# A change to a kernel

A Trainium2 kernel in raw Bass. Each change is traced through the code before it is run; then its result is given, and at the end why.

## The inputs

From the reference program:

~~~python
D_MODEL = 1024
BATCH = 1
SEQ = 1024
DEPTH = 2
GROUP_W = D_MODEL // 4
SSM_HEADS = 4
SSM_HEAD_DIM = GROUP_W // SSM_HEADS
SSM_GROUPS = 2
SSM_STATE = 128
SSM_CONV = 4
SSM_CHUNK = 128
SSM_XBC = GROUP_W + 2 * SSM_GROUPS * SSM_STATE
MLA_HEADS = 4
MLA_NOPE = 64
MLA_ROPE = 32
MLA_V = GROUP_W // MLA_HEADS
MLA_Q_RANK = 256
MLA_KV_RANK = 128
RET_HEADS = 4
RET_DK = 64
RET_DV = GROUP_W // RET_HEADS
RET_CHUNK = 128
NSA_HEADS = 4
NSA_DK = 64
NSA_DV = GROUP_W // NSA_HEADS
NSA_CMP_LEN = 32
NSA_CMP_STRIDE = 16
NSA_CMP_HID = 256
NSA_SLC_LEN = 64
NSA_TOPN = 16
NSA_WIN = 512
D_FF = 4 * D_MODEL
Q_BLOCK = 128
ROPE_THETA = 10000.0
EPS = 1e-5
NEG_INF = -1e30
FORCED_SCORE = 1e9
DEEPNORM_ALPHA = (2.0 * DEPTH) ** 0.25
DEEPNORM_BETA = (8.0 * DEPTH) ** -0.25
D_IN = sum(IN_SPLITS)
kernel_name = 'hybrid_ssd_mla_retention_nsa'
~~~

The reference program's inputs, by name, type and shape:

~~~text
x: float32 [1, 1024, 1024]
ln_emb_g: float32 [1024]
ln_emb_b: float32 [1024]
w_in: float32 [2, 1024, 3120]
conv_w: float32 [2, 4, 768]
conv_b: float32 [2, 768]
dt_bias: float32 [2, 4]
a_log: float32 [2, 4]
d_skip: float32 [2, 4]
ssm_norm_g: float32 [2, 256]
q_norm_g: float32 [2, 256]
w_uq: float32 [2, 256, 384]
kv_norm_g: float32 [2, 128]
w_ukv: float32 [2, 128, 512]
cmp_pe_k: float32 [2, 32, 64]
cmp_w1_k: float32 [2, 2048, 256]
cmp_w2_k: float32 [2, 256, 64]
cmp_pe_v: float32 [2, 32, 64]
cmp_w1_v: float32 [2, 2048, 256]
cmp_w2_v: float32 [2, 256, 64]
w_out: float32 [2, 1024, 1024]
ln1_g: float32 [2, 1024]
ln1_b: float32 [2, 1024]
w_mlp1: float32 [2, 1024, 4096]
w_mlp2: float32 [2, 4096, 1024]
ln2_g: float32 [2, 1024]
ln2_b: float32 [2, 1024]
~~~

## The kernel

This version passes the check below. Parts that the changes do not touch are left out, as marked.

~~~python
from collections import namedtuple
from contextlib import ExitStack, contextmanager
import numpy as np
import concourse.bass as bass
from concourse import mybir
F32 = mybir.dt.float32
F32R = mybir.dt.float32r
ACT = mybir.ActivationFunctionType
ALU = mybir.AluOpType
AX = mybir.AxisListType
P = 128
D = 1024
T = 1024
DEPTH = 2
NT = T // P
KT = D // P
GW = D // 4
H = 4
HD = GW // H
STATE = 128
XBC = GW + 2 * 2 * STATE
CONV = 4
QR, KVR, ROPE, NOPE = 256, 128, 32, 64
QD = NOPE + ROPE
# ... lines 25 to 27 left out
EPS = 1e-5
# ... lines 29 to 32 left out
SPLITS = dict(z=GW, xbc=XBC, dt=H, cq=QR, ckv=KVR, kr=ROPE, rq=GW, rk=GW, rv=GW, rg=GW,
              nq=GW, kc=HD, vc=HD, ks=HD, vs=HD, kw=HD, vw=HD, gate=3 * H)
COL = dict(zip(SPLITS, np.cumsum([0] + list(SPLITS.values()))[:-1].tolist()))
D_IN = sum(SPLITS.values())
# ... lines 37 to 49 left out
    scale = HD ** -0.5
# ... lines 51 to 83 left out
def phase(nc, *names):
    first = min(nc.free_semaphores)
    sems = [nc.alloc_semaphore(n, num=first + i) for i, n in enumerate(names)]
    yield namedtuple("Semaphores", names)(*sems)
    nums = [s.num for s in sems]
    assert max(nums) - min(nums) == len(nums) - 1
    nc.all_engine_barrier(sems_to_clear=range(min(nums), max(nums) + 1))
    for s in sems:
        nc.release_semaphore(s)
# ... lines 93 to 99 left out
def tokens(ap, c0, c1):
    return ap.rearrange("(t p) c -> p t c", p=P)[:, :, c0:c1]
# ... lines 102 to 109 left out
def norm_tiles(nc, c, tag):
    sb = lambda n, shape: c.enter_context(nc.sbuf_tensor(f"{tag}_{n}", shape, F32))
# ... lines 112 to 122 left out
            def _(sp):
                for t in range(NT):
                    sp.dma_start(h[:, t, :], x[t * P:(t + 1) * P, :]).then_inc(s.x_loaded, 16)
                sp.dma_start(n.gain[:], gain.partition_broadcast(P)).then_inc(s.gains_loaded, 16)
                sp.dma_start(n.bias[:], bias.partition_broadcast(P)).then_inc(s.gains_loaded, 16)
                load_first_columns(sp, ahead, next_w)
                for t in range(NT):
                    sp.wait_ge(s.normed, t + 1)
                    sp.dma_start(residual[t * P:(t + 1) * P, :], h[:, t, :]).then_inc(s.h_stored, 16)
                sp.wait_ge(s.h_stored, 16 * NT)
# ... lines 133 to 147 left out
                def lows(t):
                    for half in range(2):
                        g = 2 * t + half
                        dve.wait_ge(s.hi_copied, g + 1)
                        part = slice(4 * half, 4 * half + 4)
                        dve.tensor_tensor(lo[:, part, t * P:(t + 1) * P], tr[:, g % 8, :].rearrange("p (k n) -> p k n", k=4),
                                          hi[:, part, t * P:(t + 1) * P].bitcast(F32), ALU.subtract).then_inc(s.lo_copied, 1)
# ... lines 155 to 170 left out
            def _(pool):
                pool.memset(n.power[:], -0.5).then_inc(s.power_set, 1)
                pool.wait_ge(s.power_set, 1)
                for t in range(NT):
                    pool.wait_ge(s.var_ready, t + 1)
                    pool.tensor_tensor(n.rstd[:, t:t + 1], n.var[:, t:t + 1], n.power[:], ALU.pow).then_inc(s.rstd_ready, 1)
            @block.scalar
            def _(act):
                def highs(t):
                    for half in range(2):
                        g = 2 * t + half
                        act.wait_ge(s.turned, g + 1)
                        act.activation(hi[:, 4 * half:4 * half + 4, t * P:(t + 1) * P], tr[:, g % 8, :].rearrange("p (k n) -> p k n", k=4),
                                       ACT.Copy).then_inc(s.hi_copied, 1)
                for t in range(NT):
                    act.wait_ge(s.shift_ready, t + 1)
                    act.activation(h[:, t, :], h[:, t, :], ACT.Identity, bias=n.shift[:, t:t + 1],
                                   scale=n.rstd[:, t:t + 1]).then_inc(s.centred, 1)
                    if t >= 2:
                        highs(t - 2)
                highs(NT - 2)
                highs(NT - 1)
            @block.tensor
            def _(pe):
                for t in range(NT):
                    pe.wait_ge(s.normed, t + 1)
                    for half in range(2):
                        g = 2 * t + half
                        if g >= 8:
                            pe.wait_ge(s.lo_copied, g - 7)
                        for j in range(4):
                            k = 4 * half + j
                            mm = pe.transpose(tr[:, g % 8, j * P:(j + 1) * P], h[:, t, k * P:(k + 1) * P], ident[:])
                        mm.then_inc(s.turned, 1)
# ... lines 205 to 212 left out
    for c0, n, at in projection_groups()[0].parts:
# ... lines 214 to 219 left out
def dense(nc, l, w, h, residual, hi, lo, ahead, ident, out_rows, next_w):
# ... lines 221 to 223 left out
    with ExitStack() as c:
# ... lines 225 to 364 left out
                def _(pool):
                    pool.memset(n1.power[:], -0.5).then_inc(s.power_set, 1)
                    pool.wait_ge(s.power_set, 1)
                    for t in range(NT):
                        rstd(pool, t)
# ... lines 370 to 483 left out
        with ExitStack() as c1:
            sb1 = lambda n, shape, dt=F32R: c1.enter_context(nc.sbuf_tensor(f"mlp{l}_{n}", shape, dt))
# ... lines 486 to 489 left out
            square = sb1("square", [P, 2, 512], F32)
# ... lines 491 to 494 left out
            with nc.Block() as block:
# ... lines 496 to 517 left out
                def _(pool):
                    for m in range(NT, 2 * NT):
                        if m == NT + NT // 2:
                            bias(pool, m - 1)
                        rstd(pool, m)
                        if m > NT and m != NT + NT // 2:
                            bias(pool, m - 1)
# ... lines 525 to 578 left out
                def _(act):
# ... lines 580 to 598 left out
                    def highs(m):
                        if not last:
                            high_half(act, m, 0)
                            high_half(act, m, 1)
# ... lines 603 to 637 left out
                def _(dve):
# ... lines 639 to 641 left out
                    def square_of(g, n):
                        u = HB * g + n
                        dve.wait_ge(s.relu_ready, u + 1)
                        here = square[:, n % 2, :]
                        dve.tensor_tensor(here, here, here, ALU.mult).then_inc(s.square_ready, 1)
                    def a_low(g, n):
                        u, half, j = HB * g + n, n // 2, n % 2
                        part = slice(half * 512, (half + 1) * 512)
# ... lines 650 to 652 left out
                    def add(g, m):
                        t, half = m // 2, m % 2
                        part = h[:, t, half * 512:(half + 1) * 512]
# ... lines 656 to 667 left out
                    def lows(m):
                        if not last:
                            low_half(dve, m, 0)
                            low_half(dve, m, 1)
# ... lines 672 to 731 left out
def mixers(nc, l, proj, tab, w, ahead, ident, hi, lo, y):
# ... lines 733 to 744 left out
    with ExitStack() as c:
        sb = lambda n, shape, dt=F32: c.enter_context(nc.sbuf_tensor(f"{tag}_{n}", shape, dt))
# ... lines 747 to 761 left out
        power, ones = sb("power", [P, H]), sb("ones", [P, P])
# ... lines 763 to 772 left out
        junk, ss, rr = sb("junk", [P, GW]), sb("ss", [P, NT]), sb("rr", [P, NT])
        rope, kfac, xi, chunk = sb("rope", [P, NT, HD]), sb("kfac", [P, H]), sb("xi", [P, H]), sb("chunk", [P, 2])
        rstate, rss, rrr = sb("rstate", [P, 2, P]), sb("rss", [P, 2, H]), sb("rrr", [P, 2, H])
        over = lambda n, shape, kb: nc.alloc_sbuf_tensor_at(f"{tag}_{n}", shape, F32, offset=place + 1024 * kb)
        t1, t2, t3, t4 = (over(f"t{i}", [P, 2 * H, HD // 2], i) for i in range(4))
# ... lines 778 to 794 left out
        loaded, stored = [s.loaded0, s.loaded1], [s.stored0, s.stored1]
# ... lines 796 to 802 left out
        with nc.Block() as block:
            @block.sync
            def _(sp):
# ... lines 806 to 809 left out
                def store(g, half):
# ... lines 811 to 813 left out
                    rows = proj[half * 512:(half + 1) * 512, c0:c0 + n].rearrange("(t p) c -> p t c", p=P)
# ... lines 815 to 872 left out
            def _(pe):
# ... lines 874 to 906 left out
                def state_space(t, j):
                    here = slice(t * P, (t + 1) * P)
# ... lines 909 to 950 left out
                def retention(t, j):
# ... lines 952 to 962 left out
                    elif j == 1:
# ... lines 964 to 969 left out
                        for h in range(H):
                            rows = slice(HD * (h % 2), HD * (h % 2 + 1))
# ... lines 972 to 1016 left out
            def _(act):
# ... lines 1018 to 1026 left out
                def take_z(t):
                    act.wait_ge(s.unit_done, t + 1)
                    act.activation(z[:, t, :], acc[t % 3][:, 0:GW], ACT.Copy)
                    act.activation(dtr[:, t, :], acc[t % 3][:, GW:GW + H], ACT.Copy).then_inc(s.taken, 1)
                def take_x(ch, half):
# ... lines 1032 to 1037 left out
                    act.activation(conv[:, ch % 2, cols], acc[unit % 3][:], ACT.Identity, bias=cb[:, ch:ch + 1],
                                   scale=cw[:, ch, CONV - 1:CONV]).then_inc(s.taken, 1)
# ... lines 1040 to 1044 left out
                def take(unit):
                    g, t = GR + (unit - UT) // NT, (unit - UT) % NT
                    n = groups[g].width
                    act.wait_ge(s.unit_done, unit + 1)
                    if g > GR:
                        act.wait_ge(stored[t // 4], 16 * (g - GR))
                    act.activation(stage[:, t, 0:n], acc[unit % 3][:, 0:n], ACT.Copy).then_inc(s.taken, 1)
                def state_space(t, j):
                    if j == 0:
# ... lines 1054 to 1057 left out
                        act.activation(xb[:, t % 2, :], trp[:], ACT.Copy).then_inc(s.xb_copied, 1)
# ... lines 1059 to 1061 left out
                    elif j == 2:
                        if t:
                            act.wait_ge(s.z_silu, t)
                        act.activation(th_gate[:], z[:, t, :], ACT.Tanh, scale=0.5).then_inc(s.z_tanh, 1)
                def square(t):
                    act.wait_ge(s.y_gated, t + 1)
                    act.activation(junk[:], y_ssd[:, t, :], ACT.Square, accum_out=ss[:, t:t + 1]).then_inc(s.squared, 1)
                def retention(t, j):
                    if j == 0:
                        act.wait_ge(s.qk_turned, t + 1)
                        if t >= 2:
                            act.wait_ge(s.ret_ready, t - 1)
                        act.activation(qkT[:, t % 2, :, :].rearrange("p n q -> p (n q)"), trp[:],
                                       ACT.Copy).then_inc(s.qk_copied, 1)
                    elif j == 2:
# ... lines 1077 to 1081 left out
                        act.activation(th_gate[:], qkvg[:, t % 3, 3 * GW:4 * GW], ACT.Tanh, scale=0.5).then_inc(s.g_tanh, 1)
                def ret_square(t):
# ... lines 1084 to 1086 left out
                    act.activation(off[:], heads(y_ret[:, t, :]), ACT.Square).then_inc(s.ret_squared, 1)
# ... lines 1088 to 1130 left out
            def _(dve):
                def low_first():
                    n = groups[0].width
                    dve.wait_ge(s.whi_ready, 1)
                    dve.tensor_tensor(wlo[0][:, :, 0:n], raw[:, :, 0:n], whi[0][:, :, 0:n].bitcast(F32),
                                      ALU.subtract).then_inc(s.wlo_ready, 1)
# ... lines 1137 to 1159 left out
                def sums():
# ... lines 1161 to 1165 left out
                    dve.tensor_tensor(v4[:], tot[:], acs[:], ALU.subtract).then_inc(s.sums_copied, 1)
# ... lines 1167 to 1182 left out
                def state_space(t, j):
                    b = t % 2
                    xh = heads(xb[:, b, 0:GW])
                    if j == 0:
# ... lines 1187 to 1189 left out
                        dve.tensor_tensor(E[:], rowsp[:].rearrange("p (h l) -> p h l", h=H), per(acs[:, t, :], P),
                                          ALU.subtract).then_inc(s.e_set, 1)
# ... lines 1192 to 1244 left out
                def state_space_mean(t):
                    dve.wait_ge(s.squared, t + 1)
                    dve.tensor_scalar(ss[:, t:t + 1], ss[:, t:t + 1], 1.0 / GW, EPS, ALU.mult, ALU.add).then_inc(s.meaned, 1)
                def state_space_norm(t):
                    dve.wait_ge(s.rooted, t + 1)
                    dve.scalar_tensor_tensor(y_ssd[:, t, :], y_ssd[:, t, :], rr[:, t:t + 1], gain[:], ALU.mult, ALU.mult).then_inc(s.normed, 1)
                def rotate(t):
                    q_in = heads(qkvg[:, t % 3, 0:2 * GW])
                    x1, x2 = q_in[:, :, 0:HD // 2], q_in[:, :, HD // 2:HD]
                    cos = rope[:, t, 0:HD // 2].unsqueeze(1).to_broadcast([P, 2 * H, HD // 2])
                    sin = rope[:, t, HD // 2:HD].unsqueeze(1).to_broadcast([P, 2 * H, HD // 2])
                    dve.wait_ge(row_loaded[t % 3], 16 * (t // 3) + 16)
                    if t:
                        dve.wait_ge(s.rotated, 2 * t)
# ... lines 1259 to 1263 left out
                    dve.tensor_tensor(t4[:], x2, cos, ALU.mult).then_inc(s.products, 1)
                    dve.wait_ge(s.products, t + 1)
                    if t >= 2:
                        dve.wait_ge(s.qk_turned, t - 1)
                        dve.wait_ge(s.kv_ready, t - 1)
                    dve.tensor_tensor(qk[:, t % 2, :, 0:HD // 2], t1[:], t2[:], ALU.subtract).then_inc(s.rotated, 1)
                    dve.tensor_tensor(qk[:, t % 2, :, HD // 2:HD], t3[:], t4[:], ALU.add).then_inc(s.rotated, 1)
                    dve.wait_ge(s.rotated, 2 * t + 2)
                    k_here = qk[:, t % 2, H:2 * H, :]
                    dve.tensor_tensor(k_here, k_here, per(kfac[:]), ALU.mult).then_inc(s.k_scaled, 1)
                def retention(t, j):
                    if j == 1:
# ... lines 1276 to 1279 left out
                        for r, bank in enumerate((rowsp, cbp)):
# ... lines 1281 to 1283 left out
                    elif j == 2:
                        if t < NT - 1:
# ... lines 1286 to 1289 left out
                            for half in range(2):
                                rows = slice(HD * half, HD * (half + 1))
                                for n in range(2):
                                    here = rstate[rows, n, HD * half:HD * (half + 1)]
                                    new = newp[rows, n * P + HD * half:n * P + HD * (half + 1)]
                                    i = dve.scalar_tensor_tensor(here, here, chunk[rows, n:n + 1], new, ALU.mult, ALU.add)
# ... lines 1296 to 1305 left out
                def retention_mean(t):
# ... lines 1307 to 1311 left out
                    dve.tensor_scalar(rss[:, t % 2, :], rss[:, t % 2, :], 1.0 / HD, EPS, ALU.mult, ALU.add).then_inc(s.ret_meaned, 1)
# ... lines 1313 to 1328 left out
                        sums()
                dve.wait_ge(s.tables, 112)
                for unit in range(UT, R0 + RSTEP * (NT + 1)):
                    if unit == UT:
                        silu(NC - 1)
                    t, j = chunk_at(unit - SSTEP, S0, SSTEP)
                    if j == 0:
                        state_space_out(t)
                    elif j == 2:
                        state_space_mean(t)
                    elif j == 3:
                        state_space_norm(t)
                    t, j = chunk_at(unit, S0, SSTEP)
                    if j is not None:
                        state_space(t, j)
                    t, j = chunk_at(unit - RSTEP, R0, RSTEP)
                    if j == 1:
                        retention_mean(t)
                    elif j == 3:
                        retention_norm(t)
                    t, j = chunk_at(unit, R0, RSTEP)
                    if j is not None:
                        retention(t, j)
                    t, j = chunk_at(unit + 2, R0, RSTEP)
                    if j == 0:
                        rotate(t)
def latent(nc, tag, proj, tab, w, ident, y):
    with ExitStack() as c:
        sb = lambda n, shape: c.enter_context(nc.sbuf_tensor(f"{tag}_{n}", shape, F32))
        sbr = lambda n, shape: c.enter_context(nc.sbuf_tensor(f"{tag}_{n}", shape, F32R))
        level(nc, c, tag)
        qh, kh = sbr("qh", [QD + H, H, T]), sbr("kh", [QD + H, H, T])
        ql, kl = sbr("ql", [QD, H, T]), sbr("kl", [QD, H, T])
        masks, identr = sbr("masks", [P, 2, P]), sbr("identr", [P, P])
        v, pick = sb("v", [P, NT, H, HD + 1]), sb("pick", [H, H, P])
        with ExitStack() as c1:
            sb1 = lambda n, shape: c1.enter_context(nc.sbuf_tensor(f"{tag}_{n}", shape, F32))
            ps1 = lambda n, shape: c1.enter_context(nc.psum_tensor(f"{tag}_{n}", shape, F32))
            lat = sb1("lat", [P, NT, QR + KVR + ROPE])
# ... lines 1368 to 1510 stand in the diff
            first = lambda kt: P * max(0, kt - 4 * B)
            def score_T(kt, out):
                keys, queries = slice(kt * P, (kt + 1) * P), slice(4 * P * B + first(kt), 4 * P * (B + 1))
                return [(out, kh[:, h, keys], qh[:, h, queries]), (out, kl[:, h, keys], qh[0:QD, h, queries]),
                        (out, kh[0:QD, h, keys], ql[:, h, queries])]
            mask_T = lambda kt: (slice(first(kt), first(kt) + P), masks[:, 1, :]) if kt >= 4 * B else None
            return Sum(P, 4 * B + 4, list(range(4 * B + 4)), first, score_T, mask_T, lambda kt: v[:, kt, h, :],
                       y[:, 4 * B:4 * B + 4, h * HD:(h + 1) * HD], None, False)
        attend(nc, tag, [Branch(P, lambda i: list(range(i + 1)), score, lambda i, kt: masks[:, 0, :] if kt == i else None)],
               [head_sum(B, h) for B in range(2) for h in range(H)], lambda i: qh[QD:QD + H, :, i * P:(i + 1) * P],
               ident, identr, pick[:])
def attend(nc, tag, branches, sums, m_rows, ident, identr, pick, load_ahead=None):
    NB = len(branches)
    R = NB * H
    pieces = [[] for _ in range(NT)]
    for i in range(NT):
        for b, br in enumerate(branches):
            tiles = br.tiles(i)
            for part in range(0, len(tiles), 4):
                some = tiles[part:part + 4]
                fit = 1 << ((512 // (len(some) * br.width)).bit_length() - 1)
                for h0 in range(0, H, min(fit, H)):
                    pieces[i].append((b, some, h0, min(fit, H), part // 4))
    piece0 = np.cumsum([0] + [len(p) for p in pieces]).tolist()
    steps = [(m, kt) for m, sum_ in enumerate(sums) for kt in sum_.keys]
    ends = {n: m for n, (m, kt) in enumerate(steps) if kt == sums[m].keys[-1]}
    first_step = [min(n for n, (m, kt) in enumerate(steps) if sums[m].need > i) for i in range(NT)]
    end = [first - 3 for first in first_step]
    ahead = [i for i in range(NT) if end[i] <= 0]
    behind = {n: [] for n in range(len(steps))}
    turned_before = {n: [] for n in range(len(steps))}
    begin = 0
    for stop in sorted(set(end[len(ahead):])):
        some = [(i, at) for i in range(NT) if end[i] == stop for at in range(len(pieces[i]))]
        for n, (i, at) in enumerate(some):
            slot = begin + n * (stop - begin) // len(some)
            behind[slot].append((i, at))
            if at + 1 == len(pieces[i]):
                turned_before[slot + 2].append(i)
# ... lines 1550 to 1552 left out
    with ExitStack() as c:
        sb = lambda n, shape: c.enter_context(nc.sbuf_tensor(f"{tag}_{n}", shape, F32))
        ps = lambda n, shape: c.enter_context(nc.psum_tensor(f"{tag}_{n}", shape, F32))
        PT, sumT = sb("PT", [P, 3, 512]), sb("sumT", [HD + 1, 2, 512])
        parts, negm = sb("parts", [P, RING, R, 2]), sb("negm", [P, RING, R])
        rows, scaled = sb("rows", [P, 2, H]), sb("scaled", [P, 2, H, HD])
        S, ST, VT = ps("S", [P, 2, 512]), ps("ST", [P, 2, 512]), ps("VT", [HD + 1, 2, 512])
        back, maxT = ps("back", [P, 512]), ps("maxT", [P, 512])
        out, mT = back[:, 0:H * (HD + 1)].rearrange("p (h d) -> p h d", h=H), maxT[0:R, 0:P]
        s = c.enter_context(phase(nc, "parts_set", "scored", "part_max", "max_ready", "m_turned", "m_placed", "scored_T",
                                  "exp_ready", "valued", "sum_copied", "sum_turned", "inverted", "factored", "scaled_ready", "written"))
        with nc.Block() as block:
            if load_ahead is not None:
                @block.sync
                def _(sp):
                    load_ahead(sp)
            @block.gpsimd
            def _(pool):
                pool.memset(parts[:], 3e38).then_inc(s.parts_set, 1)
            @block.tensor
            def _(pe):
                def maxima(which):
                    for i, at in which:
                        b, some, h0, nh, part = pieces[i][at]
# ... lines 1577 to 1581 left out
                        for h in range(nh):
                            here = S[:, m % 2, h * w:(h + 1) * w]
                            masked = [(a, kt) for a, kt in enumerate(some) if br.mask(i, kt) is not None]
                            mm = pe.matmul(here, *br.score(i, h0 + h, some[0], some[-1]), start=True, stop=True)
                            for a, kt in masked:
                                mm = pe.matmul(here[:, a * br.width:(a + 1) * br.width], identr[:], br.mask(i, kt),
                                               start=False, stop=True, skip_group_check=True)
                        mm.then_inc(s.scored, 1)
                def turn_maxima(i):
# ... lines 1591 to 1593 left out
                    pe.transpose(mT, negm[:, i % RING, :], ident[:]).then_inc(s.m_turned, 1)
                def score_T(n):
                    m, kt = steps[n]
# ... lines 1597 to 1600 left out
                    mask, w, c0 = q.mask_T(kt), q.width, q.first(kt)
                    passes = q.score_T(kt, ST[0:w, n % 2, c0:512])
                    for p, (here, lhsT, rhs) in enumerate(passes):
# ... lines 1604 to 1608 left out
                def values(n):
                    m, kt = steps[n]
                    q = sums[m]
                    c0 = q.first(kt)
                    pe.wait_ge(s.exp_ready, n + 1)
                    if kt == q.keys[0] and m >= 2:
                        pe.wait_ge(s.sum_copied, m - 1)
                    pe.matmul(VT[:, m % 2, c0:512], q.values(kt), PT[0:q.width, n % 3, c0:512], start=(kt == q.keys[0]),
                              stop=(kt == q.keys[-1]), skip_group_check=True).then_inc(s.valued, 1)
# ... lines 1618 to 1642 left out
            def _(act):
                def copy_sum(m, n):
                    act.wait_ge(s.valued, n + 1)
                    if m >= 2:
                        act.wait_ge(s.sum_turned, m - 1)
                    act.activation(sumT[:, m % 2, :], VT[:, m % 2, :], ACT.Copy).then_inc(s.sum_copied, 1)
                for n, (m, kt) in enumerate(steps):
                    act.wait_ge(s.scored_T, n + 1)
                    if n >= 3:
                        act.wait_ge(s.valued, n - 2)
                    w, c0 = sums[m].width, sums[m].first(kt)
                    act.activation(PT[0:w, n % 3, c0:512], ST[0:w, n % 2, c0:512], ACT.Exp).then_inc(s.exp_ready, 1)
                    if n - 1 in ends:
                        copy_sum(ends[n - 1], n - 1)
                copy_sum(len(sums) - 1, len(steps) - 1)
            @block.vector
            def _(dve):
                def maxima(which):
                    for i, at in which:
                        b, some, h0, nh, part = pieces[i][at]
# ... lines 1663 to 1675 left out
                def place(i):
                    dve.wait_ge(s.m_turned, i + 1)
                    dve.tensor_tensor(m_rows(i), mT.unsqueeze(1).to_broadcast([R, H, P]), pick, ALU.mult).then_inc(s.m_placed, 1)
# ... lines 1679 to 1712 left out
def sparse(nc, tag, proj, tab, w, ahead, ident, y):
# ... lines 1714 to 1716 left out
    with ExitStack() as c:
        sb = lambda n, shape, dt=F32: c.enter_context(nc.sbuf_tensor(f"{tag}_{n}", shape, dt))
        off = COL["nq"]
        level(nc, c, tag)
        q1, q2 = sb("q1", [P, H, T], F32R), sb("q2", [P, H, T], F32R)
# ... lines 1722 to 1733 left out
        with ExitStack() as c1:
            sb1 = lambda n, shape: c1.enter_context(nc.sbuf_tensor(f"{tag}_{n}", shape, F32))
            ps1 = lambda n, shape: c1.enter_context(nc.psum_tensor(f"{tag}_{n}", shape, F32))
# ... lines 1737 to 1748 left out
            pq, pk = ps1("pq", [HD, 2, H, P]), ps1("pk", [P, 2, 4, P])
# ... lines 1750 to 1753 left out
            with nc.Block() as block:
                @block.sync
                def _(sp):
                    sp.dma_start(raw[:], tokens(proj, off, D_IN)).then_inc(s.raw_loaded, 16)
                    for i, n in enumerate("kv"):
                        sp.dma_start(pe_in[:, i * HD:(i + 1) * HD], w[f"cmp_pe_{n}"]).then_inc(s.loaded, 16)
                        sp.dma_start(w2[:, i, :, :], w[f"cmp_w2_{n}"].rearrange("(a p) d -> p a d", p=P)).then_inc(s.loaded, 16)
                    for dst, name in ((masks_in, "t_masks"), (mask_cmp_in, "t_mask_cmp"), (mask_cmp_T_in, "t_mask_cmp_T"),
                                      (qrows, "t_qrows"), (krows, "t_krows"), (pick, "t_pick"), (any_cmp, "t_any_cmp")):
                        sp.dma_start(dst[:], tab[name]).then_inc(s.loaded, 16)
                    for g0 in range(2):
                        if g0:
                            sp.wait_ge(s.half_read, 1)
                        for i, n in enumerate("kv"):
                            sp.dma_start(w1[i * HD:(i + 1) * HD, :, :],
                                         w[f"cmp_w1_{n}"].rearrange("(g j d) c -> g d j c", g=2, d=HD)[g0]).then_inc(s.w1_loaded, 16)
                @block.gpsimd
                def _(pool):
# ... lines 1772 to 1779 left out
                    pool.wait_ge(s.loaded, 176)
# ... lines 1781 to 1799 left out
                def _(pe):
                    pe.wait_ge(s.loaded, 176)
                    pe.wait_ge(s.raw_loaded, 16)
                    pe.transpose(ph[:, 0, 0:CMP_LEN], pe_in[:], ident[0:CMP_LEN, 0:CMP_LEN]).then_inc(s.pe_turned, 1)
                    n = 0
                    for part in ("kc", "ks", "kw"):
                        for half in range(2):
                            if n >= 2:
                                pe.wait_ge(s.kv_copied, n - 1)
                            for j in range(4):
                                t = 4 * half + j
                                if part == "kc":
                                    src, dst = raw[:, t, COL["kc"] - off:COL["ks"] - off], pk[:, n % 2, j, :]
                                else:
                                    src, dst = cols(part)[:, t, :], pk[0:HD, n % 2, j, :]
# ... lines 1815 to 1829 left out
                    for t in range(NT):
# ... lines 1831 to 1834 left out
                        mm.then_inc(s.q_turned, 1)
# ... lines 1836 to 1842 left out
                def _(act):
                    act.wait_ge(s.raw_loaded, 16)
                    act.activation(gates[:].rearrange("p t h b -> p t (h b)"), cols("gate"), ACT.Tanh, scale=0.5).then_inc(s.gate_tanh, 1)
                    for n in range(4):
                        act.wait_ge(s.turned, n + 3)
                        act.activation(k1[1 + n // 2][0:HD, (n % 2) * 512:(n % 2 + 1) * 512],
                                       pk[0:HD, n % 2, :, :].rearrange("p a b -> p (a b)"), ACT.Copy).then_inc(s.k_lo, 1)
                    act.wait_ge(s.half_read, 2)
                    for i in range(2):
                        act.activation(th[:, i, :, :], ph[:, i, 0:P].rearrange("p (a n) -> p a n", a=2)[:, :, 0:NCMP], ACT.Tanh,
                                       scale=0.5).then_inc(s.tanh_ready, 1)
                    for t in range(NT):
                        act.wait_ge(s.q_turned, t + 1)
                        act.activation(q1[0:HD, :, t * P:(t + 1) * P], pq[:, t % 2, :, :], ACT.Copy, scale=float(HD ** -0.5)).then_inc(s.q_hi, 1)
                    act.wait_ge(s.cmp_ready, 1)
                    act.wait_ge(s.zeroed, 1)
                    act.activation(k1[0][0:HD, 0:NCMP], pcmp[:, 0, 0:NCMP], ACT.Copy, scale=0.5).then_inc(s.cmp_hi, 1)
                    act.activation(v[0][0:NCMP, 0:HD], pcmp[0:NCMP, 1, 0:HD], ACT.Copy, scale=0.5)
                @block.vector
                def _(dve):
# ... lines 1863 to 1869 left out
                    for g0 in range(2):
# ... lines 1871 to 1875 left out
                        if g0 == 0:
                            for n in range(4):
                                b, here = 1 + n // 2, slice((n % 2) * 512, (n % 2 + 1) * 512)
# ... lines 1879 to 1895 left out
                    for t in range(NT):
                        here = slice(t * P, (t + 1) * P)
# ... lines 1898 to 1913 left out
        def tile_sum(i, b):
            here, w = slice(i * P, (i + 1) * P), widths_of[b]
# ... lines 1916 to 1925 left out
def hybrid_layers(nc, a, tab, out):
    proj = nc.dram_tensor("projections", (T, D_IN), F32).ap()
    residual = nc.dram_tensor("residual", (T, D), F32).ap()
    with ExitStack() as c:
        ident = c.enter_context(nc.sbuf_tensor("ident", [P, P], F32))
# ... lines 1931 to 1939 left out
            def _(sp):
                sp.dma_start(ident[:], tab["t_ident"]).then_inc(s.ident_loaded, 16)
                sp.wait_ge(s.ident_loaded, 16)
# ... lines 1943 to 1967 left out
~~~

## The check

Each version is built for the chip and then run in the instruction-level simulator with its race detector on. The run must end, and the outputs must be finite and agree with the reference within bounds. A version can fail by a data race, a semaphore race, a deadlock, NaN or inf, wrong values, a read of memory that it has not written, or a refusal by the build. The simulator fills memory that was never written with NaN and refuses most reads of bytes that still belong to an earlier tile.

## Change 1, to the kernel above

~~~diff
--- before.py
+++ after.py
@@ -1368,143 +1368,179 @@
             rope = sb1("rope", [P, NT, ROPE])
             wq, wkv = sb1("wq", [P, 2, H * QD]), sb1("wkv", [P, H * (NOPE + HD)])
             gq, gkv = sb1("gq", [P, 2]), sb1("gkv", [P, 1])
-            junk, ss, rr, power = sb1("junk", [P, NT, QR + KVR]), sb1("ss", [P, 2, NT]), sb1("rr", [P, 2, NT]), sb1("power", [P, 2, NT])
+            junk, ss, rr, power = sb1("junk", [P, NT, QR + KVR]), sb1("ss", [P, NT, 2]), sb1("rr", [P, NT, 2]), sb1("power", [P, 2])
             cT = sb1("cT", [P, 2, 3, P])
             qt, kt = sb1("qt", [P, NT, H, QD]), sb1("kt", [P, NT, H, QD])
-            HR = ROPE // 2
-            t1, t2, t3, t4 = (sb1(f"t{i}", [P, NT, H + 1, HR]) for i in range(4))
-            pc, pq, pkv = ps1("pc", [P, 2, 512]), ps1("pq", [P, 512]), ps1("pkv", [P, 512])
-            pT = ps1("pT", [P, 4, H, P])
+            HR, HALF = ROPE // 2, NT // 2
+            t1, t2, t3, t4 = (sb1(f"t{i}", [P, HALF, H + 1, HR]) for i in range(4))
+            pc, up, pT = ps1("pc", [P, 2, 512]), ps1("up", [P, 4, 512]), ps1("pT", [P, 2, H, P])
+            pq = lambda t: up[:, 2 * (t % 2), 0:H * QD]
+            pkv = lambda t: up[:, 2 * (t % 2) + 1, :].rearrange("p (h d) -> p h d", h=H)
             masks_in = sb1("masks_in", [P, 2, P])
-            s = c1.enter_context(phase(nc, "lat_loaded", "loaded", "squared", "meaned", "rooted", "power_set", "weighted",
-                                       "normed", "c_turned", "c_copied", "up_ready", "q_out", "k_out", "v_out",
-                                       "products", "rotated", "qk_turned", "q_high", "k_high", "q_copied", "k_copied", "pool_step"))
-            x = lambda ap, r: ap[:, :, :, r]
+            s = c1.enter_context(phase(nc, "lat_loaded0", "lat_loaded1", "weights_loaded", "loaded", "squared", "meaned", "rooted", "filled",
+                                       "power_set", "weighted", "c_turned", "c_copied", "up_ready", "q_out", "k_out", "v_out",
+                                       "products", "rotated", "q_turned", "k_turned", "q_high", "k_high", "q_copied", "k_copied", "pool_step"))
+            lat_loaded = [s.lat_loaded0, s.lat_loaded1]
+            here = lambda t: slice(t * P, (t + 1) * P)
             with nc.Block() as block:
                 @block.sync
                 def _(sp):
-                    sp.dma_start(lat[:], tokens(proj, COL["cq"], COL["rq"])).then_inc(s.lat_loaded, 16)
-                    sp.dma_start(wq[:], w["w_uq"].rearrange("(k p) n -> p k n", p=P)).then_inc(s.loaded, 16)
-                    sp.dma_start(wkv[:], w["w_ukv"]).then_inc(s.loaded, 16)
+                    rows = tokens(proj, COL["cq"], COL["rq"])
+                    sp.dma_start(lat[:, 0:HALF, :], rows[:, 0:HALF, :]).then_inc(s.lat_loaded0, 16)
+                    sp.dma_start(wq[:], w["w_uq"].rearrange("(k p) n -> p k n", p=P)).then_inc(s.weights_loaded, 16)
+                    sp.dma_start(wkv[:], w["w_ukv"]).then_inc(s.weights_loaded, 16)
                     with nc.allow_non_contiguous_dma(reason="384 gains, one per partition"):
-                        sp.dma_start(gq[:], w["q_norm_g"].rearrange("(k p) -> p k", p=P)).then_inc(s.loaded, 16)
-                        sp.dma_start(gkv[:], w["kv_norm_g"].rearrange("(k p) -> p k", p=P)).then_inc(s.loaded, 16)
+                        sp.dma_start(gq[:], w["q_norm_g"].rearrange("(k p) -> p k", p=P)).then_inc(s.weights_loaded, 16)
+                        sp.dma_start(gkv[:], w["kv_norm_g"].rearrange("(k p) -> p k", p=P)).then_inc(s.weights_loaded, 16)
+                    sp.dma_start(lat[:, HALF:NT, :], rows[:, HALF:NT, :]).then_inc(s.lat_loaded1, 16)
                     sp.dma_start(rope[:], tab["t_rope_mla"]).then_inc(s.loaded, 16)
                     sp.dma_start(masks_in[:], tab["t_masks"][:, 0:2, :]).then_inc(s.loaded, 16)
                     sp.dma_start(pick[:], tab["t_pick"][0:H]).then_inc(s.loaded, 16)
                 @block.gpsimd
                 def _(pool):
                     step = ordered(pool, s.pool_step)
+                    def rotate(half):
+                        ts = slice(HALF * half, HALF * (half + 1))
+                        pool.wait_ge(s.q_out, HALF * (half + 1))
+                        pool.wait_ge(s.k_out, HALF * (half + 1))
+                        if half:
+                            pool.wait_ge(s.rotated, 4)
+                        cos = lambda n: rope[:, ts, 0:HR].unsqueeze(2).to_broadcast([P, HALF, n, HR])
+                        sin = lambda n: rope[:, ts, HR:ROPE].unsqueeze(2).to_broadcast([P, HALF, n, HR])
+                        q1, q2 = qt[:, ts, :, NOPE:NOPE + HR], qt[:, ts, :, NOPE + HR:QD]
+                        kr = lat[:, ts, QR + KVR:].unsqueeze(2)
+                        for src1, src2, a0, n in ((q1, q2, 0, H), (kr[:, :, :, 0:HR], kr[:, :, :, HR:ROPE], H, 1)):
+                            part = slice(a0, a0 + n)
+                            pool.tensor_tensor(t1[:, :, part, :], src1, cos(n), ALU.mult)
+                            pool.tensor_tensor(t2[:, :, part, :], src2, sin(n), ALU.mult)
+                            pool.tensor_tensor(t3[:, :, part, :], src1, sin(n), ALU.mult)
+                            pool.tensor_tensor(t4[:, :, part, :], src2, cos(n), ALU.mult).then_inc(s.products, 1)
+                        pool.wait_ge(s.products, 2 * half + 2)
+                        key = lambda t: t[:, :, H:H + 1, :].to_broadcast([P, HALF, H, HR])
+                        pool.tensor_tensor(q1, t1[:, :, 0:H, :], t2[:, :, 0:H, :], ALU.subtract).then_inc(s.rotated, 1)
+                        pool.tensor_tensor(q2, t3[:, :, 0:H, :], t4[:, :, 0:H, :], ALU.add).then_inc(s.rotated, 1)
+                        pool.tensor_tensor(kt[:, ts, :, NOPE:NOPE + HR], key(t1), key(t2), ALU.subtract).then_inc(s.rotated, 1)
+                        pool.tensor_tensor(kt[:, ts, :, NOPE + HR:QD], key(t3), key(t4), ALU.add).then_inc(s.rotated, 1)
                     pool.memset(power[:], -0.5).then_inc(s.power_set, 1)
+                    pool.memset(v[:], 1.0).then_inc(s.filled, 1)
                     pool.wait_ge(s.power_set, 1)
-                    pool.memset(v[:], 1.0).then_inc(s.power_set, 1)
-                    pool.wait_ge(s.power_set, 2)
+                    pool.wait_ge(s.filled, 1)
                     step(pool.memset(kh[QD:QD + H, :, :].bitcast(F32), 1.0))
-                    pool.wait_ge(s.loaded, 112)
+                    for t in range(NT):
+                        pool.wait_ge(s.meaned, 2 * t + 2)
+                        pool.tensor_tensor(rr[:, t, :], ss[:, t, :], power[:], ALU.pow).then_inc(s.rooted, 1)
+                    pool.wait_ge(s.loaded, 48)
+                    rotate(0)
+                    rotate(1)
                     step(pool.tensor_copy(masks[:], masks_in[:]))
                     step(pool.tensor_copy(identr[:], ident[:]))
-                    pool.wait_ge(s.power_set, 1)
-                    pool.wait_ge(s.meaned, 2)
-                    pool.tensor_tensor(rr[:], ss[:], power[:], ALU.pow).then_inc(s.rooted, 1)
-                @block.scalar
-                def _(act):
-                    act.wait_ge(s.lat_loaded, 16)
-                    for t in range(NT):
-                        act.activation(junk[:, t, 0:QR], lat[:, t, 0:QR], ACT.Square, accum_out=ss[:, 0, t:t + 1])
-                        i = act.activation(junk[:, t, QR:QR + KVR], lat[:, t, QR:QR + KVR], ACT.Square, accum_out=ss[:, 1, t:t + 1])
-                    i.then_inc(s.squared, 1)
-                    for t in range(NT):
-                        act.wait_ge(s.up_ready, t + 1)
-                        act.activation(qt[:, t, :, :], pq[:, 0:H * QD].rearrange("p (h d) -> p h d", d=QD),
-                                       ACT.Copy).then_inc(s.q_out, 1)
-                        act.activation(kt[:, t, :, 0:NOPE], pkv[:].rearrange("p (h d) -> p h d", h=H)[:, :, 0:NOPE],
-                                       ACT.Copy).then_inc(s.k_out, 1)
-                    for t in range(NT):
-                        act.wait_ge(s.qk_turned, t + 1)
-                        here = slice(t * P, (t + 1) * P)
-                        act.activation(qh[0:QD, :, here], pT[0:QD, 2 * (t % 2), :, :], ACT.Copy,
-                                       scale=float(QD ** -0.5)).then_inc(s.q_high, 1)
-                        act.activation(kh[0:QD, :, here], pT[0:QD, 2 * (t % 2) + 1, :, :], ACT.Copy).then_inc(s.k_high, 1)
-                @block.vector
-                def _(dve):
-                    dve.wait_ge(s.loaded, 112)
-                    dve.wait_ge(s.power_set, 2)
-                    for k in range(2):
-                        dve.tensor_scalar(wq[:, k, :], wq[:, k, :], gq[:, k:k + 1], None, ALU.mult).then_inc(s.weighted, 1)
-                    dve.tensor_scalar(wkv[:], wkv[:], gkv[:, 0:1], None, ALU.mult).then_inc(s.weighted, 1)
-                    dve.wait_ge(s.squared, 1)
-                    dve.tensor_scalar(ss[:, 0, :], ss[:, 0, :], 1.0 / QR, EPS, ALU.mult, ALU.add).then_inc(s.meaned, 1)
-                    dve.tensor_scalar(ss[:, 1, :], ss[:, 1, :], 1.0 / KVR, EPS, ALU.mult, ALU.add).then_inc(s.meaned, 1)
-                    dve.wait_ge(s.rooted, 1)
-                    for t in range(NT):
-                        dve.tensor_scalar(lat[:, t, 0:QR], lat[:, t, 0:QR], rr[:, 0, t:t + 1], None, ALU.mult)
-                        dve.tensor_scalar(lat[:, t, QR:QR + KVR], lat[:, t, QR:QR + KVR], rr[:, 1, t:t + 1], None,
-                                          ALU.mult).then_inc(s.normed, 1)
-                    for t in range(NT):
-                        dve.wait_ge(s.c_turned, t + 1)
-                        if t >= 2:
-                            dve.wait_ge(s.up_ready, t - 1)
-                        dve.tensor_copy(cT[:, t % 2, :, :], pc[:, t % 2, 0:3 * P].rearrange("p (k n) -> p k n", k=3)).then_inc(s.c_copied, 1)
-                        if t:
-                            dve.wait_ge(s.k_out, t)
-                            dve.tensor_copy(v[:, t - 1, :, 0:HD], pkv[:].rearrange("p (h d) -> p h d", h=H)[:, :, NOPE:NOPE + HD]).then_inc(s.v_out, 1)
-                    dve.wait_ge(s.k_out, NT)
-                    dve.tensor_copy(v[:, NT - 1, :, 0:HD], pkv[:].rearrange("p (h d) -> p h d", h=H)[:, :, NOPE:NOPE + HD]).then_inc(s.v_out, 1)
-                    dve.wait_ge(s.q_out, NT)
-                    cos = lambda n: rope[:, :, 0:HR].unsqueeze(2).to_broadcast([P, NT, n, HR])
-                    sin = lambda n: rope[:, :, HR:ROPE].unsqueeze(2).to_broadcast([P, NT, n, HR])
-                    q1, q2 = qt[:, :, :, NOPE:NOPE + HR], qt[:, :, :, NOPE + HR:QD]
-                    kr = lat[:, :, QR + KVR:].unsqueeze(2)
-                    for src1, src2, a0, n in ((q1, q2, 0, H), (kr[:, :, :, 0:HR], kr[:, :, :, HR:ROPE], H, 1)):
-                        dst = slice(a0, a0 + n)
-                        dve.tensor_tensor(t1[:, :, dst, :], src1, cos(n), ALU.mult)
-                        dve.tensor_tensor(t2[:, :, dst, :], src2, sin(n), ALU.mult)
-                        dve.tensor_tensor(t3[:, :, dst, :], src1, sin(n), ALU.mult)
-                        dve.tensor_tensor(t4[:, :, dst, :], src2, cos(n), ALU.mult).then_inc(s.products, 1)
-                    dve.wait_ge(s.products, 2)
-                    dve.tensor_tensor(q1, t1[:, :, 0:H, :], t2[:, :, 0:H, :], ALU.subtract).then_inc(s.rotated, 1)
-                    dve.tensor_tensor(q2, t3[:, :, 0:H, :], t4[:, :, 0:H, :], ALU.add).then_inc(s.rotated, 1)
-                    for h in range(H):
-                        dve.tensor_tensor(kt[:, :, h, NOPE:NOPE + HR], t1[:, :, H, :], t2[:, :, H, :], ALU.subtract).then_inc(s.rotated, 1)
-                        dve.tensor_tensor(kt[:, :, h, NOPE + HR:QD], t3[:, :, H, :], t4[:, :, H, :], ALU.add).then_inc(s.rotated, 1)
-                    for t in range(NT):
-                        here = slice(t * P, (t + 1) * P)
-                        dve.wait_ge(s.q_high, t + 1)
-                        dve.scalar_tensor_tensor(ql[:, :, here], pT[0:QD, 2 * (t % 2), :, :], QD ** -0.5, qh[0:QD, :, here].bitcast(F32),
-                                                 ALU.mult, ALU.subtract).then_inc(s.q_copied, 1)
-                        dve.wait_ge(s.k_high, t + 1)
-                        dve.tensor_tensor(kl[:, :, here], pT[0:QD, 2 * (t % 2) + 1, :, :], kh[0:QD, :, here].bitcast(F32),
-                                          ALU.subtract).then_inc(s.k_copied, 1)
                 @block.tensor
                 def _(pe):
                     def turn(t):
-                        pe.wait_ge(s.normed, t + 1)
+                        pe.wait_ge(lat_loaded[t // HALF], 16)
                         if t >= 2:
                             pe.wait_ge(s.c_copied, t - 1)
                         for k in range(3):
                             mm = pe.transpose(pc[:, t % 2, k * P:(k + 1) * P], lat[:, t, k * P:(k + 1) * P], ident[:])
                         mm.then_inc(s.c_turned, 1)
+                    def turn_qk(t):
+                        pe.wait_ge(s.rotated, 4 * (t // HALF) + 4)
+                        if t:
+                            pe.wait_ge(s.q_copied, t)
+                        for h in range(H):
+                            mm = pe.transpose(pT[0:QD, 0, h, :], qt[:, t, h, :], ident[:])
+                        mm.then_inc(s.q_turned, 1)
+                        if t:
+                            pe.wait_ge(s.k_copied, t)
+                        for h in range(H):
+                            mm = pe.transpose(pT[0:QD, 1, h, :], kt[:, t, h, :], ident[:])
+                        mm.then_inc(s.k_turned, 1)
                     turn(0)
+                    turn(1)
                     pe.wait_ge(s.weighted, 3)
                     for t in range(NT):
-                        if t < NT - 1:
-                            turn(t + 1)
                         pe.wait_ge(s.c_copied, t + 1)
-                        if t:
-                            pe.wait_ge(s.q_out, t)
-                            pe.wait_ge(s.v_out, t)
-                        pe.matmul(pq[:, 0:H * QD], cT[:, t % 2, 0, :], wq[:, 0, :], start=True, stop=False)
-                        pe.matmul(pq[:, 0:H * QD], cT[:, t % 2, 1, :], wq[:, 1, :], start=False, stop=True)
-                        pe.matmul(pkv[:], cT[:, t % 2, 2, :], wkv[:], start=True, stop=True).then_inc(s.up_ready, 1)
-                    pe.wait_ge(s.rotated, 2 + 2 * H)
+                        if t >= 2:
+                            pe.wait_ge(s.q_out, t - 1)
+                            pe.wait_ge(s.k_out, t - 1)
+                            pe.wait_ge(s.v_out, t - 1)
+                        pe.matmul(pq(t), cT[:, t % 2, 0, :], wq[:, 0, :], start=True, stop=False)
+                        pe.matmul(pq(t), cT[:, t % 2, 1, :], wq[:, 1, :], start=False, stop=True)
+                        pe.matmul(up[:, 2 * (t % 2) + 1, :], cT[:, t % 2, 2, :], wkv[:], start=True, stop=True).then_inc(s.up_ready, 1)
+                        if t + 2 < NT:
+                            turn(t + 2)
+                        if t == NT - 2:
+                            turn_qk(0)
+                    for t in range(1, NT):
+                        turn_qk(t)
+                @block.scalar
+                def _(act):
+                    def square(t):
+                        act.wait_ge(lat_loaded[t // HALF], 16)
+                        act.activation(junk[:, t, 0:QR], lat[:, t, 0:QR], ACT.Square, accum_out=ss[:, t, 0:1])
+                        act.activation(junk[:, t, QR:QR + KVR], lat[:, t, QR:QR + KVR], ACT.Square, accum_out=ss[:, t, 1:2]).then_inc(s.squared, 1)
+                    def take(t):
+                        act.wait_ge(s.up_ready, t + 1)
+                        act.wait_ge(s.rooted, t + 1)
+                        act.activation(qt[:, t, :, :], pq(t).rearrange("p (h d) -> p h d", d=QD), ACT.Copy, scale=rr[:, t, 0:1]).then_inc(s.q_out, 1)
+                        act.activation(kt[:, t, :, 0:NOPE], pkv(t)[:, :, 0:NOPE], ACT.Copy, scale=rr[:, t, 1:2]).then_inc(s.k_out, 1)
+                    def highs(t):
+                        act.wait_ge(s.q_turned, t + 1)
+                        act.activation(qh[0:QD, :, here(t)], pT[0:QD, 0, :, :], ACT.Copy, scale=float(QD ** -0.5)).then_inc(s.q_high, 1)
+                        act.wait_ge(s.k_turned, t + 1)
+                        act.activation(kh[0:QD, :, here(t)], pT[0:QD, 1, :, :], ACT.Copy).then_inc(s.k_high, 1)
+                    for t in range(3):
+                        square(t)
                     for t in range(NT):
+                        take(t)
+                        if t + 3 < NT:
+                            square(t + 3)
+                        if t == NT - 2:
+                            highs(0)
+                    for t in range(1, NT):
+                        highs(t)
+                @block.vector
+                def _(dve):
+                    def mean(t):
+                        dve.wait_ge(s.squared, t + 1)
+                        for i, n in enumerate((QR, KVR)):
+                            dve.tensor_scalar(ss[:, t, i:i + 1], ss[:, t, i:i + 1], 1.0 / n, EPS, ALU.mult, ALU.add).then_inc(s.meaned, 1)
+                    def copy_c(t):
+                        dve.wait_ge(s.c_turned, t + 1)
                         if t >= 2:
-                            pe.wait_ge(s.q_copied, t - 1)
-                            pe.wait_ge(s.k_copied, t - 1)
-                        for h in range(H):
-                            pe.transpose(pT[0:QD, 2 * (t % 2), h, :], qt[:, t, h, :], ident[:])
-                            mm = pe.transpose(pT[0:QD, 2 * (t % 2) + 1, h, :], kt[:, t, h, :], ident[:])
-                        mm.then_inc(s.qk_turned, 1)
+                            dve.wait_ge(s.up_ready, t - 1)
+                        dve.tensor_copy(cT[:, t % 2, :, :], pc[:, t % 2, 0:3 * P].rearrange("p (k n) -> p k n", k=3)).then_inc(s.c_copied, 1)
+                    def values(t):
+                        dve.wait_ge(s.up_ready, t + 1)
+                        dve.wait_ge(s.rooted, t + 1)
+                        dve.wait_ge(s.k_out, t + 1)
+                        dve.tensor_scalar(v[:, t, :, 0:HD], pkv(t)[:, :, NOPE:NOPE + HD], rr[:, t, 1:2], None, ALU.mult).then_inc(s.v_out, 1)
+                    def lows(t):
+                        dve.wait_ge(s.q_high, t + 1)
+                        dve.scalar_tensor_tensor(ql[:, :, here(t)], pT[0:QD, 0, :, :], QD ** -0.5, qh[0:QD, :, here(t)].bitcast(F32),
+                                                 ALU.mult, ALU.subtract).then_inc(s.q_copied, 1)
+                        dve.wait_ge(s.k_high, t + 1)
+                        dve.tensor_tensor(kl[:, :, here(t)], pT[0:QD, 1, :, :], kh[0:QD, :, here(t)].bitcast(F32),
+                                          ALU.subtract).then_inc(s.k_copied, 1)
+                    dve.wait_ge(s.weights_loaded, 64)
+                    for k in range(2):
+                        dve.tensor_scalar(wq[:, k, :], wq[:, k, :], gq[:, k:k + 1], None, ALU.mult).then_inc(s.weighted, 1)
+                    dve.tensor_scalar(wkv[:], wkv[:], gkv[:, 0:1], None, ALU.mult).then_inc(s.weighted, 1)
+                    dve.wait_ge(s.filled, 1)
+                    copy_c(0)
+                    copy_c(1)
+                    mean(0)
+                    mean(1)
+                    for t in range(NT):
+                        if t + 2 < NT:
+                            mean(t + 2)
+                        values(t)
+                        if t + 2 < NT:
+                            copy_c(t + 2)
+                        if t == NT - 2:
+                            lows(0)
+                    for t in range(1, NT):
+                        lows(t)
         def score(i, h, a, z):
             return qh[0:QD, h, i * P:(i + 1) * P], kh[0:QD, h, a * P:(z + 1) * P]
         def head_sum(B, h):
~~~

### Trace

1. The diff is one hunk inside `latent`; its parts in order:
- Shapes: `ss`, `rr` become [P, NT, 2], `power` [P, 2], `t1..t4` [P, 4, 5, 16]. PSUM: `pc` 2 banks, `up` 4 banks (replacing `pq`, `pkv`), `pT` 2 banks.
- Semaphores: 25 names against 22; new are `lat_loaded0/1`, `weights_loaded`, `filled`, `q_turned`, `k_turned`; `lat_loaded`, `normed` and `qk_turned` go.
- Sync: `lat` in two halves; four weight DMAs on `weights_loaded`; three on `loaded`.
- GpSimd: the rotation moves here in halves, `pow` runs per tile, the `masks`/`identr` copies move to the end.
- TensorE: `turn` reads raw `lat`; `turn_qk` uses one bank each for q and k.
- ScalarE and VectorE: `rr` is applied at evacuation; loops are interleaved.

2. PSUM space: `pc` 2×512 fp32 = 2 banks, `up` 4, `pT` 2×4×128 = 1024 fp32 = 2. Total 8, as before (2+1+1+4). `pq(t)` writes 4×96 = 384 columns, `pkv` 512, each inside one bank. SBUF shrinks. The semaphore total grows by three; the free count depends on lines left out.

3. DMA counts: `weights_loaded` 4×16 = 64, matching `dve.wait_ge(s.weights_loaded, 64)`. `loaded` 3×16 = 48, matching the GpSimd wait; 64+48 is the old 112. Each `lat_loaded` has one DMA and waits of 16. Every wait is for a full total, so no partial count can meet it.

4. Arithmetic: the old code scaled token rows of `lat` by `rr` before the projection. Matmul output partitions are tokens (`cT` is the stationary operand), so `scale=rr[:, t, 0:1]` on q and `rr[:, t, 1:2]` on k and v is the same product. The `kr` columns 384:416 were never scaled. `ss[:, t, 0]` pairs with 1/QR and `ss[:, t, 1]` with 1/KVR. `key(t1)` broadcasts index H over four heads, replacing the `h` loop.

5. Is a per-partition `scale` with `ACT.Copy` legal? The Trainium skill, "ScalarE: Activation LUTs", states that scale and bias may be immediates or per-partition pointer operands. Copy gets special operand handling in the compiler, and for a pointer scale with it the Trainium skill does not say. A small build risk remains. GpSimd operands (`qt`, `kt`, `lat`, `rope`, `t1..t4`) are all SBUF, with four dims and partitions from dim 0.

6. Statistics chain: `square(t)` gives `squared` = t+1; `mean(t)` gives `meaned` = 2t+2; GpSimd waits 2t+2 and gives `rooted` = t+1. The first accumulate into `ss[:, t, 0:1]` has no increment; the second activation carries it on the same FIFO queue. Values: t=0 waits 2, t=7 waits 16 = 8×2. `power` is ordered by `power_set` ≥ 1.

7. Does the main loop cycle? ScalarE: squares 0–2, `take(0)` needs `up_ready` 1 and `rooted` 1. VectorE: weights, `copy_c(0)`, `copy_c(1)`, `mean(0)`, `mean(1)`, `mean(2)` (squared 3, available), `values(0)` (k_out 1). TensorE t=0 needs `c_copied` 1 only. Middle trip t=3: `mean(5)` needs `square(5)`, issued after `take(2)`; `values(3)` needs `take(3)`, which needs matmul 3, which needs `c_copied` 4 (VectorE trip 1) and `v_out` 2. `turn(5)` needs `c_copied` 4, and `copy_c(5)` follows. All dependencies point to earlier trips or to earlier steps of the same trip.

8. Does the early `turn_qk(0)` at t=6 cycle? It waits `rotated` 4, from `rotate(0)`, which follows all eight `pow` (needs `mean(7)`, VectorE trip 5, needing `square(7)` after `take(4)`) and `q_out`, `k_out` ≥ 4. All come before TensorE's trip 6 ends. `highs(0)` and `lows(0)` wait on it; then matmul 7 needs `c_copied` 8 (trip 5) and `v_out` 6. `turn_qk(1..3)` follow matmul 7; `turn_qk(4)` needs `rotated` 8, needing `take(7)`, which precedes `highs(1)`. No cycle appears.

9. `up` banks: matmuls of t write banks 2(t%2), 2(t%2)+1 after `q_out`, `k_out`, `v_out` ≥ t−1, the readers of t−2. For t=7: waits 6, tile 5 read, banks 2,3 free. Do ScalarE and VectorE read the kv bank together? The Trainium skill, "PSUM — Partial Sum Buffer", warns that two readers on one bank collide. `dve.wait_ge(s.k_out, t + 1)` in `values` puts VectorE after ScalarE's read. Meanwhile ScalarE's `take(t+1)` reads the other pair.

10. `pc` and `cT`: `turn(t)` waits `c_copied` t−1 before overwriting slot t%2; `copy_c(t)` waits `up_ready` t−1, carried by the last matmul, and matmuls complete in program order. `lat` now has only readers after its DMA.

11. `pT`: q transposes of t wait `q_copied` ≥ t, which follows `q_high` ≥ t, so both readers of bank 0 are finished; k likewise through `k_copied`. ScalarE then VectorE on each bank are ordered by `q_high`/`k_high`. While TensorE writes the k bank, ScalarE reads the q bank: different banks.

12. GpSimd rotation. The Trainium skill, "GPSIMD Engine Reference", warns that consecutive instructions are no barrier across cores. Here each core stays on its own partitions, and waits exist besides. `products` counts 2 per half: waits 2, then 4, before reading `t1..t4` and before overwriting q1, q2, which the products read. `rotate(1)` waits `rotated` 4 before rewriting `t1..t4`. `rotated` reaches 4 then 8, matching `4 * (t // HALF) + 4`.

13. Is `lat[:, 4:8, 384:]` landed when GpSimd reads it? There is no direct wait, but `meaned` 16 follows `square(7)`, which waited on `lat_loaded1`. `rope` is covered by `loaded` 48. TensorE's reads of `qt[:, t]` and `kt[:, t, :, 0:NOPE]`, written by ScalarE, are ordered through `rotated`, behind `q_out`/`k_out` ≥ 4 or 8. ScalarE's later `take(4..7)` writes other tiles than `rotate(0)` touches.

14. `v`: the memset raises `filled`; VectorE waits on it before any `values`. Column HD keeps 1.0. The `kh[QD:QD + H]` memset covers partitions 96–99, disjoint from ScalarE's 0–95. `masks` and `identr` are first read in `attend`, after the phase barrier. `ordered` is defined in lines left out.

15. Removed waits: `normed` guarded the in-place scaling, which is gone. The old `weighted` 3 wait stays ahead of the first matmul. `rr` readers on both engines wait `rooted` ≥ t+1.

16. No unordered access, short count or cycle was found. The riskiest new access is VectorE's read of the kv bank beside ScalarE's, closed by `dve.wait_ge(s.k_out, t + 1)`; next is the single-buffered `pT`, closed by `q_copied` and `k_copied`. The remaining risks are a build refusal of the pointer scale on Copy and rounding from scaling after the matmul. The version is expected to pass.

Verdict before the run: it passes the check (chance of passing: 77 in 100).

### Result

The version passed the check. It also gave the right result on a Trainium2 chip.

## Why change 1 passed

A near version failed with a data race:

~~~text
RaceCondition: Serialization hazard (Pool instruction with Q7 core 6 writing SBUF partitions 96-111 then Pool instruction with Q7 core 0 writing SBUF partitions 96-111): the earlier instruction is Pool instruction #69 and engine Pool is only synchronized with Pool instructions through #65 when the current instruction issues; two Q7 cores both reading, or both writing, the same 16 SBUF partitions at the same time can corrupt data and hang the Pool engine (seen on trn2 hardware). Make the Pool engine wait for the earlier instruction's completion before it issues the current one.
Earlier instruction:
[cut]
~~~

From that version to this one:

~~~diff
--- before.py
+++ after.py
@@ -1425,4 +1425,6 @@
                     pool.memset(v[:], 1.0).then_inc(s.filled, 1)
                     pool.wait_ge(s.power_set, 1)
+                    pool.wait_ge(s.filled, 1)
+                    step(pool.memset(kh[QD:QD + H, :, :].bitcast(F32), 1.0))
                     for t in range(NT):
                         pool.wait_ge(s.meaned, 2 * t + 2)
@@ -1430,5 +1432,4 @@
                     pool.wait_ge(s.loaded, 48)
                     rotate(0)
-                    step(pool.memset(kh[QD:QD + H, :, :].bitcast(F32), 1.0))
                     rotate(1)
                     step(pool.tensor_copy(masks[:], masks_in[:]))
~~~

The weak place is the GpSimd queue, not the PSUM banks. The near version's message states the rule: two Q7 cores both writing, or both reading, the same 16 SBUF partitions at once is a hazard, so the engine must wait for the earlier instruction's completion. It names core 6, then core 0, on partitions 96-111.

The memset of `kh[QD:QD + H, :, :]` starts at partition 96 (QD = 64+32) and covers 96–99. It is the core 0 instruction: it is the only GpSimd instruction printed in this block that does not start at partition 0, and the only one that the diff moves. A 128-partition instruction reaches those partitions through core 6. In the near version this memset stood directly after `rotate(0)`, whose four closing `tensor_tensor` writes raise `rotated` with no wait before it. Pool was synchronized only through #65, and #69 is four later, which fits the last of them.

Here the memset follows only the `power` and `v` memsets, and `pool.wait_ge(s.power_set, 1)` and `pool.wait_ge(s.filled, 1)` complete both first; the old kernel had `pool.wait_ge(s.power_set, 2)` there. The later side likely rests on `step`, from `ordered`, in lines left out.

The near version on a chip: not run.

The trace in hindsight. The pass was reached without the risk the near version exposes. Steps 7–11 closed the cycles and PSUM banks with correct counts. Step 12's "each core stays on its own partitions" holds for the rotation it speaks of but not for the queue's `kh` memset, which no step tested against the other GpSimd instructions: the message has core 0, besides core 6, writing partitions 96-111. Step 14 tested that memset against ScalarE's partitions 0–95 alone and credited `filled` to VectorE's wait, missing `pool.wait_ge(s.filled, 1)` before the memset. Steps 2 and 14 rested on left-out lines (free semaphores, `ordered`). The result settles the 25 semaphores and the pointer `scale` on `ACT.Copy` from step 5, which built and ran correctly on the chip.

To carry over. When GpSimd instructions are reordered around one that writes from a nonzero partition, such as a memset from partition 96, check that a wait or an explicit drain that covers the completion of the preceding GpSimd writes to those partitions by another Q7 core stands before it, even when the tensors differ.
